# A change to a kernel

A Trainium2 kernel in raw Bass. Each change is traced through the code before it is run; then its result is given, and at the end why.

## The inputs

From the reference program:

~~~python
D_MODEL = 2048
BATCH = 1
SEQ = 256
DEPTH = 1
GRID_W = 64
CTX_LEN = 256
D_MIX = D_MODEL
GDN_HEADS = 8
GDN_DK = 128
GDN_DV = 128
GDN_W = GDN_HEADS * GDN_DV
FOURIER_W = D_MIX - GDN_W
FOURIER_GROUPS = 8
FOURIER_GC = FOURIER_W // FOURIER_GROUPS
CONV_K = 5
CHUNK = 64
D_FF = 5632
N_MOD = 9
RMS_EPS = 1e-6
L2_EPS = 1e-6
DT_MIN = 1e-3
DT_MAX = 1e-1
P_IN = 4 * GDN_W + 4 * GDN_HEADS + FOURIER_W
kernel_name = 'hybrid_gdn_fnet_macaron_prefix'
_drawn_inputs = setup_inputs
def setup_inputs(seed: int = 0) -> dict:
    key = jax.random.key(seed)
    ks = jax.random.split(key, 24)
    f32 = jnp.float32
    nrm = lambda kk, shape, fan: jax.random.normal(kk, shape, f32) * (fan ** -0.5)
    gain = lambda kk, shape: 1.0 + 0.02 * jax.random.normal(kk, shape, f32)
    dt = jnp.exp(jax.random.uniform(ks[14], (DEPTH, 2, GDN_HEADS), f32, math.log(DT_MIN), math.log(DT_MAX)))
    return {
        'x': jax.random.normal(ks[0], (BATCH, SEQ, D_MODEL), f32),
        'c': jax.random.normal(ks[1], (BATCH, D_MODEL), f32),
        'ctx': jax.random.normal(ks[2], (BATCH, CTX_LEN, D_MODEL), f32),
        'c_ctx': jax.random.normal(ks[3], (D_MODEL,), f32),
        'w_mod': 0.5 * nrm(ks[4], (DEPTH, D_MODEL, N_MOD * D_MODEL), D_MODEL),
        'b_mod': 0.02 * jax.random.normal(ks[5], (DEPTH, N_MOD * D_MODEL), f32),
        'g_pre': gain(ks[6], (DEPTH, 3, D_MODEL)),
        'g_post': gain(ks[7], (DEPTH, 3, D_MODEL)),
        'w1_gate': nrm(ks[8], (DEPTH, D_MODEL, D_FF), D_MODEL),
        'w1_up': nrm(ks[9], (DEPTH, D_MODEL, D_FF), D_MODEL),
        'w1_down': nrm(ks[10], (DEPTH, D_FF, D_MODEL), D_FF),
        'w_in': nrm(ks[11], (DEPTH, D_MODEL, P_IN), D_MODEL),
        'conv_w': nrm(ks[12], (DEPTH, CONV_K, 3 * GDN_W), CONV_K),
        'a_log': jnp.log(jax.random.uniform(ks[13], (DEPTH, 2, GDN_HEADS), f32, 1.0, 16.0)),
        'dt_bias': dt + jnp.log(-jnp.expm1(-dt)),
        'g_onorm': gain(ks[15], (DEPTH, GDN_DV)),
        'w_out': nrm(ks[16], (DEPTH, D_MIX, D_MODEL), D_MIX),
        'w2_gate': nrm(ks[17], (DEPTH, D_MODEL, D_FF), D_MODEL),
        'w2_up': nrm(ks[18], (DEPTH, D_MODEL, D_FF), D_MODEL),
        'w2_down': nrm(ks[19], (DEPTH, D_FF, D_MODEL), D_FF),
    }
def setup_inputs(seed=0):
    import zlib
    import numpy as np
    out = dict(_drawn_inputs(seed))
    spreads = {}
    factors = {'c_ctx': 3.379, 'g_pre': 5.954, 'g_post': 7.649, 'g_onorm': 8.0}
    for name, (base, spread) in spreads.items():
        noise = np.random.default_rng([zlib.crc32(name.encode()), seed]).standard_normal(out[name].shape)
        drawn = base * np.exp(spread * noise) if base else spread * noise
        out[name] = __import__('jax').numpy.asarray(drawn.astype(out[name].dtype))
    for name, factor in factors.items():
        out[name] = (out[name] * factor).astype(out[name].dtype)
    return out
~~~

## The kernel

This version passes the check below. Parts that the changes do not touch are left out, as marked.

~~~python
from contextlib import ExitStack
import numpy as np
import concourse.bass as bass
from concourse import mybir
F32 = mybir.dt.float32
F32R = mybir.dt.float32r
ALU = mybir.AluOpType
ACT = mybir.ActivationFunctionType
ds = bass.ds
P = 128
D = 2048
KT = D // P
CTX = 256
SEQ = 256
TOK = CTX + SEQ
DFF = 5632
HEADS = 8
# ... lines 18 to 21 left out
CHUNK = 64
STEPS = TOK // CHUNK
LSTEPS = SEQ // CHUNK
# ... lines 25 to 55 left out
S_F = Segment(S_Z, 2, PAT_IN)
S_OUT = Segment(S_F, 4, PAT_IN)
S_F2 = Segment(S_OUT, ROUNDS - 1, PAT_B)
# ... lines 59 to 65 stand in the diff
def conv_total(n):
    return 16 * min(n + 1, KV_PAIRS) + 8 * max(0, n + 1 - KV_PAIRS)
def pair_bank(n):
# ... lines 69 to 74 left out
def shape_constants():
# ... lines 76 to 93 left out
    c2 = np.concatenate([x.astype(np.float64) for x in masks] + [np.cos(pc), np.sin(pc), cos_t, sin_t], 1)
    return c1, c2.astype(np.float32)
def build_layer(nc, x, c, ctx, c_ctx, w_mod, b_mod, g_pre, g_post, w1_gate, w1_up, w1_down, w_in, conv_w,
                a_log, dt_bias, g_onorm, w_out, w2_gate, w2_up, w2_down, const1, const2, out):
    with ExitStack() as es:
# ... lines 99 to 107 left out
        def sb(name, shape, offset, dt=F32):
            size = int(np.prod(shape[1:])) * 4
            assert offset % 32 == 0 and offset + size <= R_END, name
            return nc.alloc_sbuf_tensor_at(name, shape, dt, offset=offset)
# ... lines 112 to 160 left out
        R_LATE = cb.at
# ... lines 162 to 170 left out
        c2 = ra("c2", [P, C2_COLS])
        g_T = ra("g_T", [P, 2, STEPS, CHUNK])
        g_S = ra("g_S", [P, 2, STEPS, CHUNK])
        g_Y = ra("g_Y", [P, STEPS, CHUNK])
        rp = Bump(R_PARTS, R_TMP)
        kbg = rp("kbg", [P, STEPS, P])
        vb = rp("vb", [P, STEPS, P])
        n_mat = rp("n_mat", [P, STEPS, CHUNK])
        d_mat = rp("d_mat", [P, STEPS, CHUNK])
        n_T = rp("n_T", [P, 2, STEPS, CHUNK])
# ... lines 181 to 184 left out
        gam_row = rp("gam_row", [P, 2, LSTEPS, CHUNK])
        rx = Bump(R_XN + 32768, R_ACC)
        kd = rx("kd", [P, 2, STEPS, P])
        pT = rx("pT", [P, 2, LSTEPS, P])
        qg = rx("qg", [P, 2, 2, LSTEPS, CHUNK])
        wT = rx("wT", [P, STEPS, P])
        vt = rx("vt", [P, STEPS, P])
# ... lines 192 to 194 left out
        r_o = rx("r_o", [P, SEQ])
        o_out = rx("o_out", [P, SEQ])
        f_mid = rx("f_mid", [P, 2, 2 * P])
# ... lines 198 to 206 stand in the diff
        xn_f = sb("xn_f", [P, KT, TOK], R_XN)
# ... lines 208 to 214 stand in the diff
        def flat(ap):
            return ap.rearrange("p a b -> p (a b)")
        def grp(ap, g):
# ... lines 218 to 220 left out
        def every(m):
            return m.unsqueeze(1).to_broadcast([P, STEPS, m.shape[1]])
# ... lines 223 to 232 left out
        B_Y, B_XT, B_X, B_A, B_B, B_S0, B_S1, B_O = range(8)
        ps = es.enter_context(nc.psum_tensor("ps", [P, 8, 512], F32))
        def sem(name):
            return es.enter_context(nc.semaphore(name))
        vec_in, c1_in, x_re, c2_in, out_sem = sem("vec_in"), sem("c1_in"), sem("x_re"), sem("c2_in"), sem("out_sem")
        x_landed = [sem(f"x_landed{n}") for n in range(4)]
        raw_landed = [sem(f"raw_landed{n}") for n in range(RAW_SLOTS)]
        raw_free = [sem(f"raw_free{n}") for n in range(RAW_SLOTS)]
        hi_ready = sem("hi_ready")
        even_ready = sem("even_ready")
        units_done = sem("units_done")
        vecs_T, vecs_ok, c_ok, mod_T, mod_ok, mod_copied = (
            sem("vecs_T"), sem("vecs_ok"), sem("c_ok"), sem("mod_T"), sem("mod_ok"), sem("mod_copied"))
        cpad_zero = sem("cpad_zero")
        ssq_ok, ms_ok, root_ok, rb_ok, x_scaled, xT_ok, xT_used = (
            sem("ssq_ok"), sem("ms_ok"), sem("root_ok"), sem("rb_ok"), sem("x_scaled"), sem("xT_ok"), sem("xT_used"))
        v_ok, v_hi, xn_ok = sem("v_ok"), sem("v_hi"), sem("xn_ok")
        sq_ok, sq_used, gated, x_ok, scaled, consts_ok = (
            sem("sq_ok"), sem("sq_used"), sem("gated"), sem("x_ok"), sem("scaled"), sem("consts_ok"))
        kept = sem("kept")
        silu_ok, h_ok, h_hi, h_split, down_tile, down_added = (
            sem("silu_ok"), sem("h_ok"), sem("h_hi"), sem("h_split"), sem("down_tile"), sem("down_added"))
        in_copied = sem("in_copied")
        def chunk_src(w, rows, r0, n_rows, col, n_cols):
            return w[0].rearrange("(k p) n -> p k n", p=P)[:, ds(r0, n_rows), ds(col, n_cols)]
        mod_half, scaled_ctx = sem("mod_half"), sem("scaled_ctx")
# ... lines 259 to 269 stand in the diff
        }
        hs = {k: sem(k) for k in PER}
# ... lines 272 to 277 stand in the diff
                                      "ab_me", "ab_g", "ab_b", "ab_ea", "abT", "abT_ok", "gcum", "gexp", "ab_bg")}
        class Head:
            def __init__(self, eng, h):
                self.eng, self.h = eng, h
            def wait(self, name, n=None):
                self.eng.wait_ge(hs[name], self.h * PER[name] + (PER[name] if n is None else n))
            def last(self, *names):
                self.ago(1, *names)
            def ago(self, back_by, *names):
                if self.h >= back_by:
                    for name in names:
                        self.eng.wait_ge(hs[name], (self.h - back_by + 1) * PER[name])
# ... lines 290 to 293 left out
        def _(sp):
            def load(seg, i, n, src):
# ... lines 296 to 298 left out
                sp.wait_ge(raw_free[slot], per * i + lap + 1)
                k = src.shape[1] if len(src.shape) == 3 else 1
                dst = raw[:, slot, :].rearrange("p (k n) -> p k n", k=k)
                sp.dma_start(dst, src).then_inc(raw_landed[slot], 16)
# ... lines 303 to 321 left out
            for t in range(4):
                src = (ctx if t < 2 else x)[0, (t % 2) * P:(t % 2 + 1) * P, :]
                sp.dma_start(x_in[:, t, :], src).then_inc(x_landed[t], 16)
# ... lines 325 to 343 left out
            with sp.Fori(0, 2) as i:
                load_pairs(S_Q, i, w_in, 0)
            with sp.Fori(0, 2) as i:
                load_pairs(S_Z, i, w_in, 3072)
            with sp.Fori(0, 2) as i:
                load_pairs(S_F, i, w_in, 4096 + 4 * HEADS)
# ... lines 350 to 356 stand in the diff
            with sp.Fori(0, S_OUT.iters) as i:
                load_pairs(S_OUT, i, w_out, 0)
            with sp.Fori(0, S_F2.iters) as i:
                load_round(S_F2, i, i, None, w2_gate, w2_up, w2_down)
            load_round(S_F2L, 0, ROUNDS - 1, None, w2_gate, w2_up, w2_down)
            for t in range(2):
                sp.wait_ge(out_copied, 4 * (t + 1))
                sp.dma_start(out[0, t * P:(t + 1) * P, :], out_rows[:, t, :]).then_inc(out_sem, 16)
            sp.wait_ge(out_sem, 32)
        @block.gpsimd
        def _(pool):
# ... lines 368 to 375 left out
            for t in range(4):
                src = (ctx if t < 2 else x)[0, (t % 2) * P:(t % 2 + 1) * P, :]
# ... lines 378 to 396 stand in the diff
                nc.scalar.activation(ab_e, ab_e, ACT.Exp, scale=-1.0).then_inc(A["ab_e"], 1)
                nc.scalar.activation(ealog[:], alog[:], ACT.Exp).then_inc(A["ab_ea"], 1)
# ... lines 399 to 401 left out
            if part == 2:
                act.wait_ge(A["ab_m"], 1)
                nc.scalar.activation(ab_ln, ab_ln, ACT.Exp).then_inc(A["ab_me"], 1)
            if part == 3:
                act.wait_ge(A["gcum"], 1)
                nc.scalar.activation(sc_all[:, K_GAMMA:N_SC].rearrange("p k h s -> p (k h s)"),
                                     ps[:, 6, 0:256], ACT.Exp).then_inc(A["gexp"], 1)
        def mixer_act(act, split_first):
            def decays(a):
                a.wait("e_mm")
                a.last("n_half")
                nc.scalar.activation(flat(d_mat[:]), ps[:, B_A, :], ACT.Exp).then_inc(hs["e_exp"], 1)
# ... lines 414 to 431 stand in the diff
                m.last("p_half")
                nc.scalar.activation(flat(dT[:]), ps[:, B_A, 0:SEQ], ACT.Exp).then_inc(hs["dT_exp"], 1)
            def fnet_mid(m):
                m.wait("f_a")
                m.last("f_b")
                nc.scalar.activation(flat(f_mid[:]), ps[:, B_A, :], ACT.Copy).then_inc(hs["f_mid_ok"], 1)
            def fnet_hi(m):
                m.wait("f_v")
                nc.scalar.activation(flat(xn2[:, 0, m.h + HEADS:m.h + HEADS + 1, :]), f_out[:], ACT.Copy)\
                    .then_inc(hs["f_hi"], 1)
            def w_out_of(m):
                m.wait("w_mm")
                m.last("oT_mm")
                for half, rows in enumerate(HALVES):
                    nc.scalar.activation(wT[:, :, rows],
                                         ps[:, B_XT + half, :].rearrange("p (s c) -> p s c", c=CHUNK),
                                         ACT.Copy).then_inc(hs["w_ok"], 1)
            def vt_out_of(m, g):
                m.wait("vt_mm", g + 1)
                m.last("u_ok")
                nc.scalar.activation(flat(grp(vt, g)), ps[:, (B_Y, B_XT)[g], :], ACT.Copy).then_inc(hs["vt_ok"], 1)
# ... lines 453 to 456 left out
            def out_root(b):
                b.wait("oss_mm")
                b.last("o_n1")
                nc.scalar.activation(r_o[:], ps[:, B_O, SEQ:2 * SEQ], ACT.Ln, scale=1.0 / P, bias=eps_b)\
                    .then_inc(hs["oss_ln"], 1)
                b.wait("oss_ln")
                nc.scalar.activation(r_o[:], r_o[:], ACT.Exp, scale=-0.5).then_inc(hs["oss_inv"], 1)
            def out_hi(b):
                b.wait("o_n2")
                nc.scalar.activation(flat(xn2[:, 0, b.h:b.h + 1, :]), o_out[:], ACT.Copy).then_inc(hs["o_hi"], 1)
# ... lines 467 to 496 stand in the diff
                n = len(seg.pattern) if j == len(seg.at) else seg.at[j]
                p = seg.pos + n
# ... lines 499 to 504 left out
                nc.scalar.activation(parts[:, unit % PART_SLOTS, 0, :], raw[:, slot, b * UNIT:(b + 1) * UNIT],
                                     ACT.Copy).then_inc(hi_ready, 1)
            def ffn_round(seg, i, G, N, gpart, row=None, last=False, j0=0):
                ubase = PART_SLOTS + 2 * (seg.weight + j0) + 2 * len(seg.at) * i
                for u in range(24):
                    if u in (8, 16):
                        s = u // 8 - 1
                        act.wait_ge(h_ok, 2 * G + s + 2)
                        nc.scalar.activation(gpart[:, 0, 2 * s:2 * s + 2, :], h_f32[:, :, 0:N],
                                             ACT.Copy).then_inc(h_hi, 1)
# ... lines 515 to 522 left out
                    if row is not None and u == 20:
                        act.wait_ge(mod_mm, row - 1)
                        act.wait_ge(mod_ok, row + 7)
                        nc.scalar.activation(mod_row[:], ps[:, 7, :], ACT.Copy).then_inc(mod_copied, 1)
# ... lines 527 to 646 left out
            def evict(n, N):
# ... lines 648 to 654 left out
                if n >= CONV_PAIRS:
                    t = 2 * (n - KV_PAIRS)
                    nc.scalar.activation(qzf[:, t:t + 2, :], ps[:, bank:bank + 2, 0:N],
                                         ACT.Silu if n < Z_PAIRS else ACT.Copy).then_inc(proj_copied, 1)
# ... lines 659 to 664 left out
            def norm_root(h):
# ... lines 666 to 674 left out
                nc.scalar.activation(r_k, r_k, ACT.Exp, scale=-0.5).then_inc(nr_ok, 1)
                nc.scalar.activation(r_q, r_q, ACT.Exp, scale=-0.5, bias=lnp_b).then_inc(nr_ok, 1)
            act.wait_ge(const_ok, 2)
            for n, (seg, i, pr) in enumerate(PROJ):
# ... lines 679 to 681 left out
                for uu in range(4):
# ... lines 683 to 686 left out
                        gates_act(act, ((8, 1), (8, 3), (9, 2), (11, 1)).index((n, uu)))
                    v = 4 * (n - Z_PAIRS) + uu
# ... lines 689 to 694 stand in the diff
                act.wait_ge(units_done, PART_SLOTS + 2 * seg.weight + 8 * i + 4 * pr + 4)
                evict(n, N)
# ... lines 697 to 699 left out
            norm_root(HEADS - 1)
            def split_first():
                act.wait_ge(hs["p_ok"], HEADS * PER["p_ok"])
                act.wait_ge(hs["qg_ok"], HEADS)
                act.wait_ge(hs["vt_mm"], HEADS * PER["vt_mm"])
                for b in range(2):
                    unit = 2 * S_OUT.weight + b
                    act.wait_ge(raw_landed[S_OUT.pos % RAW_SLOTS], 16 * (S_OUT.pos // RAW_SLOTS + 1))
                    nc.scalar.activation(parts[:, unit % PART_SLOTS, 0, :],
                                         raw[:, S_OUT.pos % RAW_SLOTS, b * UNIT:(b + 1) * UNIT],
                                         ACT.Copy).then_inc(hi_ready, 1)
# ... lines 711 to 725 left out
        def gates_dve(dve, part):
# ... lines 727 to 761 left out
            if part == 6:
                dve.wait_ge(A["gexp"], 1)
# ... lines 764 to 767 left out
        def mixer_dve(dve, split_first):
# ... lines 769 to 776 left out
            def chunk_half(a):
                a.wait("e_exp")
                a.wait("kk_mm")
                a.last("nT_mm")
                nc.vector.tensor_tensor(flat(n_mat[:]), flat(d_mat[:]), ps[:, B_B, :], ALU.mult).then_inc(hs["n_half"], 1)
            def chunk_matrix(a):
                a.wait("sb_ok")
                a.wait("n_half")
# ... lines 785 to 796 stand in the diff
                S = g_S[:, a.h % 2]
                nc.vector.tensor_tensor(S, n_T[:, a.h % 2], every(M1T), ALU.mult).then_inc(hs["s_half"], 1)
                a.wait("s_half")
                nc.vector.tensor_tensor(S, every(PAIR_ID), S, ALU.subtract).then_inc(hs["s_init"], 1)
            def token_k(m, g, part):
                src = ps[:, (B_A, B_B)[g], :].rearrange("p (s c) -> p s c", s=4)
                if part == 0:
                    m.wait("kT", g + 1)
                    m.ago(2, "dh_mm")
                    nc.vector.tensor_tensor(grp(kd[:, m.h % 2], g), src, coef(m, K_KD, g), ALU.mult)\
                        .then_inc(hs["kd_ok"], 1)
                else:
                    m.last("w_mm")
                    nc.vector.tensor_tensor(grp(kbg, g), src, coef(m, K_BG, g), ALU.mult).then_inc(hs["kbg_ok"], 1)
            def level_Y(m, lv):
                m.wait("y_mm", lv + 1)
# ... lines 813 to 825 stand in the diff
                    m.wait("s_ok", lv)
                else:
                    m.wait("s_init")
                S = flat(g_S[:, m.h % 2])
                nc.vector.tensor_tensor(S, S, ps[:, B_X, :], ALU.subtract).then_inc(hs["s_ok"], 1)
            def query_gates(m):
                m.wait("gam_exp")
                m.ago(2, "oT_mm")
                q4 = qzf[:, m.h, :].rearrange("p (c j) -> p c j", j=CHUNK)
                nc.vector.tensor_tensor(qg[:, m.h % 2], gam_row[:],
                                        q4.unsqueeze(1).to_broadcast([P, 2, LSTEPS, CHUNK]), ALU.mult)\
                    .then_inc(hs["qg_ok"], 1)
            def query_half(m):
                m.wait("dT_exp")
                m.wait("qk_mm")
                nc.vector.tensor_tensor(flat(p_h[:]), flat(dT[:]), ps[:, B_B, 0:SEQ], ALU.mult).then_inc(hs["p_half"], 1)
            def query_matrix(m):
                m.wait("p_half")
                m.ago(2, "oT_mm")
                low, high = HALVES
                for rows, t, src in ((low, slice(0, 4), p_h[low]), (high, slice(0, 3), p_h[high, 2::-1, :]),
                                     (high, slice(3, 4), p_h[high, 3:4, :])):
                    nc.vector.tensor_tensor(pT[rows, m.h % 2, t, rows], src,
                                            P_INCL[rows].unsqueeze(1).to_broadcast([CHUNK, src.shape[1], CHUNK]),
                                            ALU.mult).then_inc(hs["p_ok"], 1)
            def fnet_out(m):
                m.wait("f_b")
                m.last("f_hi")
                nc.vector.tensor_copy(f_out[:], ps[:, B_B, 0:SEQ]).then_inc(hs["f_v"], 1)
# ... lines 855 to 859 left out
            def scan_u(b, s):
                b.wait("wh_mm", s)
                nc.vector.tensor_tensor(u_buf[:, s % 2, :], vt[:, s, :], ps[:, B_S0, 256:256 + P], ALU.subtract)\
                    .then_inc(hs["u_ok"], 1)
            def scan_state(b, s):
                b.wait("dh_mm", s + 1)
                if s == 0:
                    nc.vector.tensor_copy(st[:], ps[:, B_S0:B_S1 + 1, 0:P]).then_inc(hs["st_ok"], 1)
                    return
                b.wait("st_ok", 2 * s - 1)
                for d, c_ in enumerate((s, high_block(back(s)))):
                    nc.vector.scalar_tensor_tensor(st[:, d, :], st[:, d, :],
                                                   sc_all[:, K_LASTF + d, b.h, c_:c_ + 1], ps[:, B_S0 + d, 0:P],
                                                   ALU.mult, ALU.add).then_inc(hs["st_ok"], 1)
            def output(b):
                b.wait("oss_inv")
                b.last("o_hi")
                nc.vector.scalar_tensor_tensor(o_out[:], ps[:, B_O, 0:SEQ], onorm[:, 0:1], r_o[:],
                                               ALU.mult, ALU.mult).then_inc(hs["o_n1"], 1)
                b.wait("o_n1")
                nc.vector.tensor_tensor(o_out[:], o_out[:], qzf[:, HEADS + b.h, :], ALU.mult)\
                    .then_inc(hs["o_n2"], 1)
            def output_lo(b):
                b.wait("o_hi")
                nc.vector.tensor_tensor(flat(xn2[:, 1, b.h:b.h + 1, :]), o_out[:],
                                        flat(xn2[:, 0, b.h:b.h + 1, :]).bitcast(F32), ALU.subtract)\
                    .then_inc(hs["o_lo"], 1)
            dve.wait_ge(units_done, PART_SLOTS + 2 * S_OUT.weight)
# ... lines 888 to 905 stand in the diff
                            scan_state(b, s)
                        if s == 2:
                            split_first()
                    output(b)
                    output_lo(b)
# ... lines 911 to 913 left out
                if b:
                    scan_state(b, 0)
# ... lines 916 to 982 stand in the diff
            own_n = [0]
            def link(ins):
# ... lines 985 to 1001 left out
            def mac(seg, i, n, k, both):
# ... lines 1003 to 1008 left out
                for s in range(0 if both else 1, 2):
                    if k == 0:
                        ins = nc.vector.tensor_scalar(macc[:, s, :], raw[:, slot, :], cs[:, k, s:s + 1], None, ALU.mult)
                    else:
                        ins = nc.vector.scalar_tensor_tensor(macc[:, s, :], raw[:, slot, :], cs[:, k, s:s + 1],
# ... lines 1014 to 1081 left out
            def place_mod(row):
                dve.wait_ge(mod_T, row + 7)
                src = ps[:, 5, :].rearrange("p (j c t) -> p t c j", c=4, t=32)
                for s in range(2):
                    ins = nc.vector.tensor_tensor(
# ... lines 1087 to 1178 left out
            def pre(r, N, a, dst):
# ... lines 1180 to 1187 left out
                for k in range(KT):
                    for s in range(s0, 2):
                        c0 = (s - s0) * SEQ
                        ins = nc.vector.scalar_tensor_tensor(a[:, k, c0:c0 + SEQ], a[:, k, c0:c0 + SEQ],
# ... lines 1192 to 1265 left out
        def gates_pe(pe, part):
            A = ab_sem
# ... lines 1268 to 1280 left out
            if part == 1:
                pe.wait_ge(A["abT_ok"], 4)
                pe.wait_ge(masks_in, 16)
# ... lines 1284 to 1287 left out
        def mixer_pe(pe):
            def mm(o, lhsT, rhs, start=True, stop=True):
                return nc.tensor.matmul(o, lhsT, rhs, start=start, stop=stop)
            def inc(ins, name):
                ins.then_inc(hs[name], 1)
            def pair_mm(bank, col, lhsT, rhs, width=CHUNK):
                for rows in HALVES:
                    last = mm(ps[rows, bank, col:col + width], lhsT[rows], rhs[rows])
# ... lines 1296 to 1306 stand in the diff
                inc(last, "kk_mm")
            def token_tiles(bank, tile, g):
                for n in range(3):
                    t0 = 256 * g + CHUNK * n
                    nc.tensor.transpose(ps[:, bank, P * n:P * n + P], kv[:, tile, t0:t0 + P], ident)
                for rows, c_ in zip(HALVES, (4 * g + 3, 4 * g)):
                    last = mm(ps[rows, bank, 3 * P:4 * P], k_chunk(tile, c_), ident)
                return last
            def token_k(m, g, a):
                if g == 0:
                    if a:
                        a.wait("e_exp")
                    m.last("f_mid_ok")
                    m.wait("nT_ok")
                else:
                    if a:
# ... lines 1323 to 1364 stand in the diff
            def fnet_positions(m):
                m.wait("f_mid_ok")
                m.wait("p_half")
                for n, (f, t) in enumerate(((0, 0), (0, 1), (1, 0), (1, 1))):
                    last = mm(ps[:, B_B, 0:SEQ], f_mid[:, t, P * f:P * f + P], dft_t[:, f, t, :], n == 0, n == 3)
                inc(last, "f_b")
            def y_level(m, lv):
                if lv:
                    m.wait("t_ok", lv)
                    m.wait("y_ok", lv)
                else:
                    m.wait("t_init")
                    m.last("vt_ok")
                    m.wait("nT_ok")
# ... lines 1379 to 1397 stand in the diff
            def solve_w(m):
                m.wait("s_ok")
                m.wait("t_ok")
                m.wait("kbg_ok")
                for s in range(STEPS):
                    for half, c_ in enumerate((s, high_block(back(s)))):
# ... lines 1404 to 1407 left out
            def solve_v(m, g):
                m.wait("vb_ok")
                if g:
                    m.wait("w_ok")
# ... lines 1412 to 1417 left out
            def scan_read(b, s):
                b.wait("st_ok", 2 * s - 1)
                mm(ps[0:64, B_S0, 256:256 + P], wT[:, s, 0:64], st[:, 0, :])
                inc(mm(ps[64:128, B_S0, 256:256 + P], wT[:, s, 64:128], st[:, 1, :]), "wh_mm")
                if s >= 4:
                    t = s - 4
                    if t == 0:
                        b.wait("qg_ok")
                        b.last("o_n1")
                    for d, c_ in enumerate((t, LSTEPS - 1 - t)):
                        mm(ps[:, B_O, CHUNK * c_:CHUNK * c_ + CHUNK], st[:, d, :], qg[:, b.h % 2, d, c_, :],
                           t == 0 and d == 0, False)
            def scan_write(b, s):
                if s:
                    b.wait("u_ok", s)
                    u = u_buf[:, s % 2, :]
                else:
                    b.wait("vt_ok")
                    b.wait("w_ok")
                    b.wait("kd_ok")
                    b.last("u_ok", "st_ok")
                    u = vt[:, 0, :]
                if s < STEPS - 1:
                    mm(ps[:, B_S0, 0:P], kd[0:64, b.h % 2, s, :], u[0:64])
                    last = mm(ps[:, B_S1, 0:P], kd[64:128, b.h % 2, high_block(back(s)), :], u[64:128])
                if s >= 4:
                    t = s - 4
                    b.wait("p_ok")
                    o = ps[:, B_O, 0:SEQ].rearrange("p (c j) -> p c j", j=CHUNK)
                    if t < 2:
                        last = mm(o[:, t:4 - t:3 - 2 * t, :], u, pT[:, b.h % 2, t, :], False, False)
                    else:
                        mm(o[:, t, :], u, pT[:, b.h % 2, t, 0:CHUNK], False, False)
                        last = mm(o[:, 3 - t, :], u, pT[:, b.h % 2, t, CHUNK:P], False, t == 3)
                inc(last, "dh_mm" if s < STEPS - 1 else "oT_mm")
            def out_sums(b):
                b.wait("osq")
                inc(mm(ps[:, B_O, SEQ:2 * SEQ], ones, sq_o[:]), "oss_mm")
            pe.wait_ge(norm_ok, 2 * HEADS)
            pe.wait_ge(nln_ok, 2 * HEADS)
            pe.wait_ge(tile_ok, CONV_PAIRS)
            pe.wait_ge(proj_copied, len(PROJ) - CONV_PAIRS)
            pe.wait_ge(pz_ok, 1)
            for i in range(-1, HEADS + 1):
                a, m, b = heads_of(pe, i)
                if a:
                    decay_sums(a)
                    products_k(a)
                if b:
# ... lines 1467 to 1473 stand in the diff
                            scan_write(b, s)
                        out_sums(b)
                    continue
                y_level(m, 0)
# ... lines 1478 to 1527 stand in the diff
                    scan_write(b, 7)
                fnet_positions(m)
# ... lines 1530 to 1535 left out
        def _(pe):
# ... lines 1537 to 1726 left out
            for n, (seg, i, pr) in enumerate(PROJ):
                N, a = (TOK, xn) if n < KV_PAIRS else (SEQ, lat)
                was = n - 3
# ... lines 1730 to 1743 left out
                            pe.wait_ge(ab_sem["gexp"], 1)
# ... lines 1745 to 1794 left out
~~~

## The check

Each version is built for the chip and then run in the instruction-level simulator with its race detector on. The run must end, and the outputs must be finite and agree with the reference within bounds. A version can fail by a data race, a semaphore race, a deadlock, NaN or inf, wrong values, a read of memory that it has not written, or a refusal by the build. The simulator fills memory that was never written with NaN and refuses most reads of bytes that still belong to an earlier tile.

## Change 1, to the kernel above

~~~diff
--- before.py
+++ after.py
@@ -59,7 +59,8 @@
 S_F2L = Segment(S_F2, 1, PAT_B)
 N_FULL = 4
 N_PAIR = 10
-C2_COLS = N_PAIR * CHUNK + 2 * P + 4 * SEQ
+N_EARLY = 5
+C2_COLS = (N_PAIR - N_EARLY) * CHUNK + 2 * P + 4 * SEQ
 PROJ = ([(S_KV, n // 2, n % 2) for n in range(8)] + [(S_Q, n // 2, n % 2) for n in range(4)]
         + [(S_Z, n // 2, n % 2) for n in range(4)] + [(S_F, n // 2, n % 2) for n in range(4)])
 KV_PAIRS, CONV_PAIRS, Z_PAIRS = 8, 12, 16
@@ -198,9 +199,9 @@
         f_out = rx("f_out", [P, SEQ])
         mask = [masks4[:, n, :] for n in range(N_FULL)]
         INCL = mask[0]
-        pair_mask = [c2[:, n * CHUNK:(n + 1) * CHUNK] for n in range(N_PAIR)]
-        PAIR_ID, P_INCL, P_STRICT, M1, M1T = pair_mask[:5]
-        LEVEL = pair_mask[5:]
+        early = sb("early", [P, N_EARLY, CHUNK], R_LATE + 4 * P)
+        PAIR_ID, P_INCL, P_STRICT, _, M1T = (early[:, n, :] for n in range(N_EARLY))
+        LEVEL = [c2[:, n * CHUNK:(n + 1) * CHUNK] for n in range(N_PAIR - N_EARLY)]
         cv = sb("cv", [P, 4, TOK], R_QZ + 8192)
         gate_buf = sb("gate_buf", [32, 4, TOK], R_QZ)
         ab_x, ab_e, ab_w, ab_ln = (gate_buf[:, n, :] for n in range(4))
@@ -208,7 +209,7 @@
         def spare(n):
             return xn_f[:, 2 * n:2 * n + 2, 0:CTX]
         eps_b, lnp_b = ssq[:, 0:1], ssq[:, 1:2]
-        C_DFT = N_PAIR * CHUNK
+        C_DFT = (N_PAIR - N_EARLY) * CHUNK
         dft_c = c2[:, C_DFT:C_DFT + 2 * P]
         dft_t = c2[:, C_DFT + 2 * P:].rearrange("p (f t n) -> p f t n", f=2, t=2)
         HALVES = (slice(0, CHUNK), slice(CHUNK, P))
@@ -259,11 +260,11 @@
         xt_ok, pick_ok, mac_ctx, mod_mm = sem("xt_ok"), sem("pick_ok"), sem("mac_ctx"), sem("mod_mm")
         PER = {
             "gm_ok": 1, "e_mm": 1, "e_exp": 1, "kk_mm": 1, "sb_ok": 1, "n_half": 1, "n_ok": 1, "nT_mm": 1, "nT_ok": 1,
-            "t_half": 1, "t_init": 1, "s_half": 1, "s_init": 1,
+            "t_init": 1, "s_half": 1, "s_init": 1,
             "kT": 2, "kd_ok": 2, "kbg_ok": 2, "vT": 2, "vb_ok": 8, "gam_mm": 1, "gam_exp": 1, "qg_ok": 1, "dT_mm": 1,
             "dT_exp": 1, "qk_mm": 1, "p_half": 1, "p_ok": 3, "f_a": 1, "f_mid_ok": 1, "f_b": 1, "f_v": 1, "f_hi": 1,
             "f_lo": 1,
-            "y_mm": 5, "y_ok": 5, "xt_mm": 4, "x_mm": 5, "t_ok": 4, "s_ok": 5, "w_mm": 1, "w_ok": 2, "vt_mm": 2,
+            "y_mm": 5, "y_ok": 5, "x_mm": 5, "t_ok": 4, "s_ok": 5, "w_mm": 1, "w_ok": 2, "vt_mm": 2,
             "vt_ok": 2,
             "wh_mm": 7, "u_ok": 7, "dh_mm": 7, "st_ok": 13, "oT_mm": 1, "osq": 1, "oss_mm": 1, "oss_ln": 1,
             "oss_inv": 1, "o_n1": 1, "o_n2": 1, "o_hi": 1, "o_lo": 1,
@@ -272,6 +273,7 @@
         center_ok, conv_op, tile_ok, proj_copied, masks_in, const_ok, pz_ok = (
             sem("center_ok"), sem("conv_op"), sem("tile_ok"), sem("proj_copied"), sem("masks_in"), sem("const_ok"),
             sem("pz_ok"))
+        early_in = sem("early_in")
         nsq_ok, nss_mm, nln_ok, nr_ok, norm_ok = sem("nsq_ok"), sem("nss_mm"), sem("nln_ok"), sem("nr_ok"), sem("norm_ok")
         out_copied, out_T = sem("out_copied"), sem("out_T")
         ab_sem = {k: sem(k) for k in ("ab_x", "ab_abs", "ab_e", "ab_ln", "ab_w", "ab_r0", "ab_rw", "ab_r", "ab_sp", "ab_m",
@@ -350,7 +352,7 @@
             for slot in range(RAW_SLOTS):
                 p = S_OUT.pos + (slot - S_OUT.pos) % RAW_SLOTS
                 sp.wait_ge(raw_free[slot], p // RAW_SLOTS + 1)
-            sp.dma_start(c2[:], const2[:, N_FULL * P:]).then_inc(c2_in, 16)
+            sp.dma_start(c2[:], const2[:, N_FULL * P + N_EARLY * CHUNK:]).then_inc(c2_in, 16)
             sp.wait_ge(hs["vt_mm"], HEADS * PER["vt_mm"])
             sp.wait_ge(hs["s_ok"], HEADS * PER["s_ok"])
             sp.wait_ge(hs["p_ok"], HEADS * PER["p_ok"])
@@ -378,19 +380,23 @@
                 pool.dma_start(x_again[:, t, :], src).then_inc(x_re, 16)
             pool.wait_ge(mod_ok, 16)
             pool.dma_start(masks4[:].rearrange("p n c -> p (n c)"), const2[:, 0:N_FULL * P]).then_inc(masks_in, 16)
+            pool.wait_ge(ab_sem["gexp"], 1)
+            pool.dma_start(early[:].rearrange("p n c -> p (n c)"),
+                           const2[:, N_FULL * P:N_FULL * P + N_EARLY * CHUNK]).then_inc(early_in, 16)
             def strict_beta(a):
                 a.last("n_ok")
                 nc.gpsimd.tensor_tensor(strict_b[:], every(P_STRICT),
                                         sc_all[:, K_BETA, a.h, :].unsqueeze(2).to_broadcast([P, STEPS, CHUNK]),
                                         ALU.mult).then_inc(hs["sb_ok"], 1)
             pool.wait_ge(units_done, PART_SLOTS + 2 * S_OUT.weight)
-            pool.wait_ge(c2_in, 16)
+            pool.wait_ge(early_in, 16)
             pool.wait_ge(ab_sem["abT_ok"], 4)
             for h in range(HEADS):
                 strict_beta(Head(pool, h))
         def gates_act(act, part):
             A = ab_sem
             if part == 0:
+                nc.scalar.preload_act_table_set("natural_log_exp_and_others")
                 act.wait_ge(A["ab_x"], 1)
                 nc.scalar.activation(ab_e, ab_x, ACT.Abs).then_inc(A["ab_abs"], 1)
                 act.wait_ge(A["ab_abs"], 1)
@@ -414,18 +420,18 @@
             def transposed(a):
                 a.wait("nT_mm")
                 a.ago(2, "y_mm", "s_half")
-                nc.scalar.activation(flat(n_T[:, a.h % 2]), ps[:, B_A, :], ACT.Copy).then_inc(hs["nT_ok"], 1)
+                nc.scalar.activation(flat(n_T[:, a.h % 2]), ps[:, B_B, :], ACT.Copy).then_inc(hs["nT_ok"], 1)
             def values(m, g):
                 m.wait("vT", g + 1)
                 m.last("vt_mm")
                 for c_ in range(4):
-                    nc.scalar.activation(vb[:, 4 * g + c_, :], ps[:, B_B, P * c_:P * c_ + P], ACT.Copy,
+                    nc.scalar.activation(vb[:, 4 * g + c_, :], ps[:, B_A, P * c_:P * c_ + P], ACT.Copy,
                                          scale=sc_all[:, K_BETA, m.h, 4 * g + c_:4 * g + c_ + 1])\
                         .then_inc(hs["vb_ok"], 1)
             def gamma_rows(m):
                 m.wait("gam_mm")
                 m.last("qg_ok")
-                nc.scalar.activation(gam_row[:].rearrange("p d c j -> p (d c j)"), ps[:, B_A, :], ACT.Exp)\
+                nc.scalar.activation(gam_row[:].rearrange("p d c j -> p (d c j)"), ps[:, B_B, :], ACT.Exp)\
                     .then_inc(hs["gam_exp"], 1)
             def query_decays(m):
                 m.wait("dT_mm")
@@ -467,30 +473,33 @@
             act.wait_ge(norm_ok, 2 * HEADS)
             for i in range(-1, HEADS + 1):
                 a, m, b = heads_of(act, i)
+                was = Head(act, i - 2) if i >= 2 else None
                 if a:
                     decays(a)
+                if was:
+                    out_root(was)
+                    out_hi(was)
+                if m:
+                    query_decays(m)
                 if a:
                     transposed(a)
                 if m:
                     values(m, 0)
                     gamma_rows(m)
                     values(m, 1)
-                    query_decays(m)
                     fnet_mid(m)
                 if i == HEADS:
                     split_first()
                 if b:
                     out_squares(b)
                 if m:
+                    fnet_hi(m)
                     w_out_of(m)
                     vt_out_of(m, 0)
-                if b:
-                    out_root(b)
-                if m:
                     vt_out_of(m, 1)
-                    fnet_hi(m)
-                if b:
-                    out_hi(b)
+            last = Head(act, HEADS - 1)
+            out_root(last)
+            out_hi(last)
         @block.scalar
         def _(act):
             def split_hi(seg, i, j, b):
@@ -689,6 +698,7 @@
                     if v >= 0 and v % 2 == 0:
                         if v == 0:
                             act.wait_ge(tile_ok, CONV_PAIRS)
+                            nc.scalar.preload_act_table_set("natural_log_exp_and_others")
                         norm_squares(v // 2)
                         if v:
                             norm_root(v // 2 - 1)
@@ -785,12 +795,8 @@
                 nc.vector.tensor_tensor(flat(n_mat[:]), flat(n_mat[:]), flat(strict_b[:]), ALU.mult)\
                     .then_inc(hs["n_ok"], 1)
             def start_T(a):
-                a.wait("n_ok")
-                a.ago(2, "vt_mm")
-                T = g_T[:, a.h % 2]
-                nc.vector.tensor_tensor(T, n_mat[:], every(M1), ALU.mult).then_inc(hs["t_half"], 1)
-                a.wait("t_half")
-                nc.vector.tensor_tensor(T, every(PAIR_ID), T, ALU.subtract).then_inc(hs["t_init"], 1)
+                a.wait("s_init")
+                nc.vector.transpose(flat(g_T[:, a.h % 2]), flat(g_S[:, a.h % 2])).then_inc(hs["t_init"], 1)
             def start_S(a):
                 a.wait("nT_ok")
                 a.ago(2, "vt_mm")
@@ -813,13 +819,8 @@
                 nc.vector.tensor_tensor(g_Y[:], ps[:, B_Y, :].rearrange("p (s c) -> p s c", c=CHUNK), every(LEVEL[lv]),
                                         ALU.mult).then_inc(hs["y_ok"], 1)
             def level_T(m, lv):
-                m.wait("xt_mm", lv + 1)
-                if lv:
-                    m.wait("t_ok", lv)
-                else:
-                    m.wait("t_init")
-                T = flat(g_T[:, m.h % 2])
-                nc.vector.tensor_tensor(T, T, ps[:, B_XT, :], ALU.subtract).then_inc(hs["t_ok"], 1)
+                m.wait("s_ok", lv + 1)
+                nc.vector.transpose(flat(g_T[:, m.h % 2]), flat(g_S[:, m.h % 2])).then_inc(hs["t_ok"], 1)
             def level_S(m, lv):
                 m.wait("x_mm", lv + 1)
                 if lv:
@@ -888,18 +889,18 @@
             dve.wait_ge(norm_ok, 2 * HEADS)
             dve.wait_ge(proj_copied, len(PROJ) - CONV_PAIRS)
             dve.wait_ge(tile_ok, CONV_PAIRS)
-            dve.wait_ge(c2_in, 16)
-            dve.wait_ge(masks_in, 16)
-            nc.vector.memset(pT[:], 0.0).then_inc(pz_ok, 1)
+            dve.wait_ge(early_in, 16)
             gates(0)
             gates(1)
-            dve.wait_ge(pz_ok, 1)
             for i in range(-1, HEADS + 1):
                 a, m, b = heads_of(dve, i)
+                was = Head(dve, i - 2) if i >= 2 else None
                 if b:
                     b.wait("vt_ok")
                 if i == HEADS:
                     scan_state(b, 0)
+                    output(was)
+                    output_lo(was)
                     for s in range(1, STEPS):
                         scan_u(b, s)
                         if s < STEPS - 1:
@@ -916,67 +917,70 @@
                 if a:
                     chunk_matrix(a)
                 if not m:
+                    start_S(a)
                     start_T(a)
-                    start_S(a)
+                    nc.vector.memset(pT[:], 0.0).then_inc(pz_ok, 1)
+                    dve.wait_ge(pz_ok, 1)
+                    dve.wait_ge(c2_in, 16)
                     continue
+                if was:
+                    output(was)
+                    output_lo(was)
                 level_Y(m, 0)
                 if b:
                     scan_u(b, 1)
                 token_k(m, 0, 0)
                 token_k(m, 0, 1)
+                level_S(m, 0)
+                if b:
+                    scan_state(b, 1)
                 level_T(m, 0)
-                if b:
-                    scan_state(b, 1)
                 token_k(m, 1, 0)
                 token_k(m, 1, 1)
-                level_S(m, 0)
                 if b:
                     scan_u(b, 2)
                 level_Y(m, 1)
                 if b:
                     scan_state(b, 2)
+                level_S(m, 1)
+                if b:
+                    scan_u(b, 3)
+                level_T(m, 1)
+                if b:
+                    scan_state(b, 3)
+                level_Y(m, 2)
+                if b:
+                    scan_u(b, 4)
+                if a:
+                    start_S(a)
+                level_S(m, 2)
+                level_T(m, 2)
+                if b:
+                    scan_state(b, 4)
+                query_gates(m)
+                if b:
+                    scan_u(b, 5)
+                level_Y(m, 3)
+                if b:
+                    scan_state(b, 5)
                 if a:
                     start_T(a)
-                level_T(m, 1)
-                if b:
-                    scan_u(b, 3)
-                level_S(m, 1)
-                if b:
-                    scan_state(b, 3)
-                if a:
-                    start_S(a)
-                level_Y(m, 2)
-                if b:
-                    scan_u(b, 4)
-                level_T(m, 2)
-                if b:
-                    scan_state(b, 4)
-                level_S(m, 2)
-                if b:
-                    scan_u(b, 5)
-                level_Y(m, 3)
-                if b:
-                    scan_state(b, 5)
-                query_gates(m)
+                level_S(m, 3)
+                if b:
+                    scan_u(b, 6)
                 level_T(m, 3)
-                if b:
-                    scan_u(b, 6)
-                level_S(m, 3)
+                query_half(m)
                 if b:
                     scan_state(b, 6)
+                query_matrix(m)
                 level_Y(m, 4)
                 if b:
                     scan_u(b, 7)
-                query_half(m)
-                level_S(m, 4)
-                query_matrix(m)
-                fnet_out(m)
                 if i + 2 < HEADS:
                     gates(i + 2)
+                level_S(m, 4)
+                fnet_out(m)
                 fnet_lo(m)
-                if b:
-                    output(b)
-                    output_lo(b)
         @block.vector
         def _(dve):
             own = sem("dve_own")
@@ -1296,11 +1300,12 @@
                 return last
             def decay_sums(a):
                 a.wait("gm_ok")
-                a.last("nT_ok")
+                a.last("e_exp")
                 a.ago(2, "f_mid_ok")
                 inc(mm(ps[:, B_A, :], INCL, flat(gm[:, a.h % 2])), "e_mm")
             def products_k(a):
                 a.ago(2, "f_v")
+                a.last("nT_ok")
                 for s in range(STEPS):
                     for rows, c_ in zip(HALVES, (s, high_chunk(s))):
                         last = mm(ps[rows, B_B, CHUNK * s:CHUNK * s + CHUNK], k_chunk(a.h, c_), k_chunk(a.h, c_))
@@ -1323,42 +1328,42 @@
                         a.wait("n_half")
                     m.last("f_v")
                 inc(token_tiles((B_A, B_B)[g], m.h, g), "kT")
-            def transposed(a):
+            def transposed(a, m):
                 a.wait("n_ok")
-                if a.h:
-                    a.eng.wait_ge(hs["kbg_ok"], (a.h - 1) * PER["kbg_ok"] + 1)
+                if m:
+                    m.wait("kbg_ok", 2)
                 for s in range(STEPS):
-                    last = pair_mm(B_A, CHUNK * s, n_mat[:, s, :], PAIR_ID)
+                    last = pair_mm(B_B, CHUNK * s, n_mat[:, s, :], PAIR_ID)
                 inc(last, "nT_mm")
             def token_v(m, g):
                 if g == 0:
-                    m.wait("kbg_ok", 2)
+                    m.wait("dT_exp")
                 else:
                     m.wait("vb_ok", 4)
-                inc(token_tiles(B_B, HEADS + m.h, g), "vT")
+                inc(token_tiles(B_A, HEADS + m.h, g), "vT")
             def gamma_rows(m, a):
-                m.wait("kbg_ok", 1)
+                m.wait("kbg_ok", 2)
                 if a:
                     a.wait("nT_ok")
                 for c_ in range(LSTEPS):
                     g1 = sc_all[:, K_G, m.h, 4 + c_:5 + c_].to_broadcast([P, P])
                     step = 4 + (c_ + 1) % 4 - c_
-                    o = ps[:, B_A, :].rearrange("p (n j) -> p n j", j=CHUNK)[:, c_:c_ + step + 1:step, :]
+                    o = ps[:, B_B, :].rearrange("p (n j) -> p n j", j=CHUNK)[:, c_:c_ + step + 1:step, :]
                     last = mm(o, g1, INCL)
                 inc(last, "gam_mm")
             def query_decays(m):
-                m.wait("gam_exp")
+                m.wait("kbg_ok", 1)
                 for c_ in range(LSTEPS):
                     last = pair_mm(B_A, CHUNK * c_, gm[:, m.h % 2, 4 + c_, :], P_INCL)
                 inc(last, "dT_mm")
             def products_q(m):
-                m.wait("vb_ok", 8)
+                m.wait("gam_exp")
                 for n in range(LSTEPS):
                     for rows, c_ in zip(HALVES, (n, high_chunk(n))):
                         last = mm(ps[rows, B_B, CHUNK * n:CHUNK * n + CHUNK], k_chunk(m.h, 4 + c_), q_chunk(m.h, c_))
                 inc(last, "qk_mm")
             def fnet_channels(m):
-                m.wait("dT_exp")
+                m.wait("vb_ok", 8)
                 for t in range(2):
                     last = mm(ps[:, B_A, 256 * t:256 * t + 256], qzf[:, 2 * HEADS + m.h, P * t:P * t + P], dft_c)
                 inc(last, "f_a")
@@ -1379,19 +1384,12 @@
                 for s in range(STEPS):
                     last = pair_mm(B_Y, CHUNK * s, n_T[:, m.h % 2, s, :], g_T[:, m.h % 2, s, :])
                 inc(last, "y_mm")
-            def xt_level(m, lv):
+            def x_level(m, lv):
                 m.wait("y_ok", lv + 1)
                 if lv:
                     m.wait("s_ok", lv)
                 else:
                     m.wait("s_init")
-                for s in range(STEPS):
-                    last = pair_mm(B_XT, CHUNK * s, g_S[:, m.h % 2, s, :], g_Y[:, s, :])
-                inc(last, "xt_mm")
-            def x_level(m, lv):
-                if lv == 4:
-                    m.wait("y_ok", 5)
-                    m.wait("s_ok", 4)
                 for s in range(STEPS):
                     last = pair_mm(B_X, CHUNK * s, g_Y[:, s, :], g_S[:, m.h % 2, s, :])
                 inc(last, "x_mm")
@@ -1467,7 +1465,7 @@
                     scan_write(b, 0)
                 if not m:
                     if a:
-                        transposed(a)
+                        transposed(a, None)
                     else:
                         for s in range(1, STEPS):
                             scan_read(b, s)
@@ -1478,50 +1476,46 @@
                 if b:
                     scan_read(b, 1)
                 token_k(m, 0, a)
+                x_level(m, 0)
+                if b:
+                    scan_write(b, 1)
                 token_k(m, 1, a)
-                xt_level(m, 0)
-                if b:
-                    scan_write(b, 1)
-                x_level(m, 0)
                 if b:
                     scan_read(b, 2)
                 y_level(m, 1)
                 if b:
                     scan_write(b, 2)
+                query_decays(m)
+                x_level(m, 1)
+                if b:
+                    scan_read(b, 3)
                 if a:
-                    transposed(a)
-                xt_level(m, 1)
-                if b:
-                    scan_read(b, 3)
-                x_level(m, 1)
+                    transposed(a, m)
                 if b:
                     scan_write(b, 3)
                 y_level(m, 2)
                 if b:
                     scan_read(b, 4)
+                x_level(m, 2)
                 token_v(m, 0)
+                if b:
+                    scan_write(b, 4)
                 gamma_rows(m, a)
-                xt_level(m, 2)
-                if b:
-                    scan_write(b, 4)
-                x_level(m, 2)
                 if b:
                     scan_read(b, 5)
                 y_level(m, 3)
                 if b:
                     scan_write(b, 5)
+                x_level(m, 3)
                 token_v(m, 1)
-                query_decays(m)
-                xt_level(m, 3)
                 if b:
                     scan_read(b, 6)
-                x_level(m, 3)
+                products_q(m)
                 if b:
                     scan_write(b, 6)
                 y_level(m, 4)
                 if b:
                     scan_read(b, 7)
-                products_q(m)
                 fnet_channels(m)
                 x_level(m, 4)
                 if b:
~~~

### Trace

1. The diff, in its order.
   - Constants: `N_EARLY = 5`; `C2_COLS` loses 320 columns. `g_T`, `g_S` and `g_Y`, which `ra` lays out after `c2`, move by 1280 bytes.
   - `early` [128,5,64] is placed at `R_LATE + 4 * P`. Five masks move to it, `M1` is dropped, and `LEVEL` and `C_DFT` are re-based in `c2`.
   - `PER` loses `t_half` and `xt_mm`. `early_in` is added.
   - SP loads a shorter `c2`. Pool loads `early` after `gexp`, then waits on `early_in`.
   - ACT: two table preloads, reads swapped between B_A and B_B, and `out_root`/`out_hi` delayed by one head.
   - DVE: `start_T` and `level_T` become transposes of `g_S`. The waits on `c2_in` and `masks_in` are replaced by `early_in`. The `pT` memset moves into trip -1, and `output` is delayed by one head.
   - PE: banks swapped in `transposed`, `token_v`, `gamma_rows`; `xt_level` removed; order changed.

2. Mask columns. `const2[:, N_FULL * P:N_FULL * P + N_EARLY * CHUNK]` is columns 512 to 831, five masks of 64, matching `early`. `c2` then starts at 832 and holds five level masks (320 columns), 256 columns of `dft_c` and 1024 of `dft_t`. `C_DFT` = 320 and `C2_COLS` = 320 + 256 + 1024 = 1600 agree. `M1` keeps its place in `early`, unnamed, so `M1T` is still index 4. The indices are right.

3. Space for `early`: 5*64*4 = 1280 bytes, starting 512 bytes past `R_LATE`. `sb` asserts alignment and the end bound. What else occupies that range is in left-out lines, so nothing is concluded against it.

4. Does DVE still have the masks after losing `masks_in`? PE in `gates_pe` part 1 has `pe.wait_ge(masks_in, 16)`. The `gcum` and `gexp` steps follow it, Pool waits `gexp` before the `early` DMA, and DVE waits `early_in` at 16, the full count. The Trainium skill's DMA page says only the full 16 means that all data landed, and that two DMAs on one queue do not order each other. Here the order comes through the semaphore chain rather than the queue, so `masks4` is covered.

5. Is a 32×32 transpose enough for `g_T`? The skill's VectorE page says the DVE transposes 32×32 blocks independently, so a full 64×64 transpose would be wrong. `t_ok` is 4 per head: T is rebuilt after the initial pair stage and levels 0 to 3 only. Block sizes would run 2, 4, 8, 16, 32, and only level 4 joins two 32-blocks into 64. So S is still diagonal in 32-blocks at each transpose, if the level masks double as the counts suggest (their construction is left out). Algebra: the old T update subtracted `g_S`ᵀ·Y = T·Y, whose transpose Yᵀ·S is what `level_S` subtracts from S. The values agree on that reading.

6. Order of `level_T` on DVE: `m.wait("s_ok", lv + 1)` waits for the `level_S` increment just before it, closing the read-after-write. The write to `g_T` must follow PE's `y_mm` read; `s_ok` needs `x_mm`, which needs `y_ok`, which needs `y_mm`. It closes.

7. Does a DVE write to `g_S` before `c2_in` meet a raw load? `dve.wait_ge(units_done, PART_SLOTS + 2 * S_OUT.weight)` stands above. PE finishes those units after the splits have read raw. SP issues the S_OUT loads only after its `vt_mm`, `s_ok` and `p_ok` totals. No conflict shows.

8. Bank swaps for a middle head: `query_decays` on PE waits `kbg_ok` 1, so group 0's k tiles have been read from B_A. `token_v` 0 waits `dT_exp` before rewriting B_A. `fnet_channels` waits `vb_ok` 8. On B_B, `transposed` waits `kbg_ok` 2, `gamma_rows` waits `nT_ok`, `products_q` waits `gam_exp`, and `f_b` waits `p_half`. Each bank has one chain.

9. The moved memset. Before, DVE ran `nc.vector.memset(pT[:], 0.0).then_inc(pz_ok, 1)` ahead of `gates(0)`. Now it stands in trip i = -1, under `if not m:`, after `start_S(a)` and `start_T(a)`. Who waits on `pz_ok`? DVE itself, just after the memset, and also PE, in a line that the diff does not touch:
   `pe.wait_ge(pz_ok, 1)` directly above `for i in range(-1, HEADS + 1):` in `mixer_pe`.
   The question is whether DVE can reach its memset while PE stands at that wait.

10. Trip i = -1, head 0, values run by hand. `pz_ok` = 0.
   - PE is held before its loop, so `decay_sums(a)` has not issued and `e_mm` = 0. `products_k` and `transposed(a, None)` are also unissued, so `kk_mm` = 0 and `nT_mm` = 0.
   - ACT in `decays(a)` waits `e_mm` at 1. It is held, so `e_exp` = 0. `transposed` behind it cannot raise `nT_ok`.
   - DVE passes `early_in` and runs `gates(0)` and `gates(1)`. For head 0, `chunk_half` needs `a.wait("e_exp")` at 1 and `kk_mm` at 1. `chunk_matrix` needs `a.wait("n_half")`, which `chunk_half` raises. `start_S` needs `a.wait("nT_ok")`, and `start_T` needs `s_init`. All of these stand before the memset.
   - Pool can raise `sb_ok` for head 0, but that alone does not satisfy `n_half`.
   The circle is PE on `pz_ok`, DVE on `n_half`/`e_exp`/`nT_ok`, ACT on `e_mm`, PE again.

11. Could anything else raise `pz_ok`? Its only printed increment is the memset. `decay_sums`, the only printed source of `e_mm`, is called only inside the PE loop. DVE executes its stream in order, so the memset cannot overtake the waits. Even if the call of `chunk_half` in a left-out line is set aside, `start_S` waits `nT_ok`, which needs `nT_mm` from PE's loop, so the circle holds on printed lines alone.

12. Remaining places, briefly. `out_root(was)` on ACT waits `oss_mm` of head i-2, whose sums PE issued in the trip before. In the last DVE trip, `output(was)` handles head 6 and `output(b)` head 7; ACT closes with `out_root(last)`. `scan_read` at t = 0 waits `b.last("o_n1")`, and DVE's delayed `output` comes before the scan steps that need it. No second circle shows.

13. Weighing. The masks, transposes, bank chains and raw reuse close on the lines traced. The `pz_ok` circle does not depend on timing: PE's unchanged wait precedes its first mixer matmul, while its increment now follows results of that matmul on every schedule. The unseen occupant of `early`'s bytes is only a possibility. The forecast is that the run stops at head 0 with PE, ACT and DVE waiting on each other.

Verdict before the run: it deadlocks (chance of passing: 3 in 100).

### Result

The version deadlocked.

~~~text
DeadlockException: Deadlock detected!
simulate(): machine quiescent with 14 timeline(s) still parked — deadlock:
  Core 0: PE waits for DVE, DVE waits for ACT, ACT waits for PE.
  The program has branches, so an instruction said to be still to come may never run.
  Core 0: PE is stuck at I-11690 (EventSemaphore, just before kernel.py:1294): pz_ok (Sem216) is 0 and must be >= 1. DVE I-4838 (Memset, kernel.py:922) would add 1, but comes 7 instructions after I-4827, where DVE is stuck.
  Core 0: DVE is stuck at I-4827 (EventSemaphore, just before kernel.py:791): e_exp (Sem159) is 0
~~~

## Trying a fix

Steps 9 to 11 found this circle: the message's PE at pz_ok 0 of 1 and DVE at e_exp 0, with the memset 7 instructions later, match them. The repair must put PE's wait after head 0's transposed(a, None), still before any read of pT.

~~~diff
--- before.py
+++ after.py
@@ -1456,5 +1456,4 @@
             pe.wait_ge(tile_ok, CONV_PAIRS)
             pe.wait_ge(proj_copied, len(PROJ) - CONV_PAIRS)
-            pe.wait_ge(pz_ok, 1)
             for i in range(-1, HEADS + 1):
                 a, m, b = heads_of(pe, i)
@@ -1467,4 +1466,5 @@
                     if a:
                         transposed(a, None)
+                        pe.wait_ge(pz_ok, 1)
                     else:
                         for s in range(1, STEPS):
~~~

PE now issues e_mm, kk_mm and nT_mm before waiting, which is all that DVE needs from it to reach the memset. gm_ok and n_ok order the PE work that now starts earlier, and pT is read only in trip 1. The bytes under early, the level masks and the new table preloads remain unseen or untried. These could hold a second fault, but the traced waits close, so a pass is likelier. Chance of passing: 82 in 100.

The patched version passed the check.

The pass confirms that the moved wait breaks the circle; the patched version was not run on a chip. It cures the hang but adds more order than needed: DVE waits on `pz_ok` itself before it writes `pT` in `query_matrix`, and PE's `b.wait("p_ok")` follows those writes, so the reads are already ordered. By these lines "must put PE's wait" is false, and PE's trip 0 gives up its overlap with the memset. "Read only in trip 1" is false too: `pT` is read in trips 1 to 8. What raises `gm_ok` is left out, so what the try says of `gm_ok` rests on lines that are not printed.

## Why change 1 failed

The rule comes from the code: a wait must not precede, in its engine's stream, the work that the matching increment depends on. Before the change the memset stood ahead of every wait in DVE's loop, so PE's early wait was harmless.

A chip would be expected to hang too (not run): the Trainium skill's hang page names an unsatisfiable set of semaphore waits as a usual cause.

The trace in hindsight. The forecast was right. Steps 9 to 11 decided it: the unchanged PE wait, head 0 run with `pz_ok` at 0, and the search for another increment. Step 1 has one slip: it says that DVE's wait on `c2_in` is replaced by `early_in`, but the diff moves that wait into trip -1, after the memset. This does not touch the verdict. Step 3 left the neighbours of `early` open, step 4 used the partly printed gates chain, step 5 the unprinted level masks, and step 7 unprinted split and PE lines. DVE reaching `chunk_half` shows that the `early` load arrived. The patched version keeps the other edits, so in the simulator the placement, the transposes, the bank chains and the delayed output raise no fault. Step 12's claim of no second circle is likewise borne out there.

To carry over. When an initialising write moves later in its engine's stream, list every wait on its semaphore on every engine, and check that none stands before work that the write's new predecessors wait for.
